# A change to a kernel

A Trainium2 kernel in Tile. Each change is traced through the code before it is run; then its result is given, and at the end why.

## The inputs

From the reference program:

~~~python
D_MODEL = 2048
BATCH = 1
SEQ = 512
DEPTH = 1
DEC_BATCH = 8
DEC_SEQ = 8
PAST_LEN = 512
PAGE_SIZE = 128
RET_HEADS = 4
RET_DK = 256
RET_DV = 256
RET_WIDTH = RET_HEADS * RET_DV
RET_CHUNK = 128
NSA_HEADS = 16
NSA_KV = 4
NSA_REP = NSA_HEADS // NSA_KV
HEAD_DIM = 64
NSA_WIDTH = NSA_HEADS * HEAD_DIM
CMP_LEN = 32
CMP_STRIDE = 16
CMP_HIDDEN = 256
SEL_BLK = 64
SEL_TOPK = 16
WINDOW = 512
WIN_QBLK = 128
SEL_QBLK = 32
SCALE = HEAD_DIM ** -0.5
D_MIX = RET_WIDTH + NSA_WIDTH
SPLITS = (RET_HEADS * RET_DK, RET_HEADS * RET_DK, RET_WIDTH, RET_WIDTH, NSA_WIDTH, 6 * NSA_KV * HEAD_DIM, 3 * NSA_HEADS)
D_IN = sum(SPLITS)
D_FF = 5632
CONV_W = 3
EPS = 1e-6
kernel_name = 'retnet_nsa_hymba_convffn_step'
_drawn_inputs = setup_inputs
def setup_inputs(seed: int = 0) -> dict:
    key = jax.random.key(seed)
    ks = iter(jax.random.split(key, 32))
    def nrm(shape, scale):
        return jax.random.normal(next(ks), shape, jnp.float32) * scale
    n_pages = PAST_LEN // PAGE_SIZE
    n_used = DEC_BATCH * n_pages
    n_pool = n_used + max(1, n_used // 4)
    win_buf = min(WINDOW, PAST_LEN)
    L = DEPTH
    return {
        'x_prompt': nrm((BATCH, SEQ, D_MODEL), 1.0),
        'x_sample': nrm((DEC_BATCH, DEC_SEQ, D_MODEL), 1.0),
        'cache_kv': nrm((L, n_pool, PAGE_SIZE, 4, NSA_KV, HEAD_DIM), 1.0),
        'cache_win': nrm((L, DEC_BATCH, win_buf, 2, NSA_KV, HEAD_DIM), 1.0),
        'state_ret': nrm((L, DEC_BATCH, RET_HEADS, RET_DK, RET_DV), 0.5),
        'state_conv': nrm((L, DEC_BATCH, CONV_W - 1, 2 * D_FF), 1.0),
        'page_table': jax.random.permutation(next(ks), n_pool)[:n_used].reshape(DEC_BATCH, n_pages).astype(jnp.int32),
        'g_attn': 1.0 + nrm((L, D_MODEL), 0.1),
        'w_in': nrm((L, D_MODEL, D_IN), D_MODEL ** -0.5),
        'q_norm': 1.0 + nrm((L, HEAD_DIM), 0.1),
        'k_norm_cmp': 1.0 + nrm((L, HEAD_DIM), 0.1),
        'k_norm_slc': 1.0 + nrm((L, HEAD_DIM), 0.1),
        'k_norm_win': 1.0 + nrm((L, HEAD_DIM), 0.1),
        'cmp_pe': nrm((L, 2, CMP_LEN, HEAD_DIM), 0.5),
        'cmp_w1': nrm((L, 2, CMP_LEN, HEAD_DIM, CMP_HIDDEN), (CMP_LEN * HEAD_DIM) ** -0.5),
        'cmp_b1': nrm((L, 2, CMP_HIDDEN), 0.01),
        'cmp_w2': nrm((L, 2, CMP_HIDDEN, HEAD_DIM), CMP_HIDDEN ** -0.5),
        'cmp_b2': nrm((L, 2, HEAD_DIM), 0.01),
        'ret_gn': 1.0 + nrm((L, RET_HEADS, RET_DV), 0.1),
        'w_out': nrm((L, D_MIX, D_MODEL), D_MIX ** -0.5),
        'g_ffn': 1.0 + nrm((L, D_MODEL), 0.1),
        'w_up': nrm((L, D_MODEL, 2 * D_FF), D_MODEL ** -0.5),
        'conv_w': nrm((L, CONV_W, 2 * D_FF), CONV_W ** -0.5),
        'conv_b': nrm((L, 2 * D_FF), 0.01),
        'w_down': nrm((L, D_FF, D_MODEL), D_FF ** -0.5),
    }
def setup_inputs(seed=0):
    import zlib
    import numpy as np
    out = dict(_drawn_inputs(seed))
    spreads = {}
    factors = {'q_norm': 3.494, 'k_norm_cmp': 8.0, 'cmp_b1': 8.0, 'cmp_b2': 8.0, 'conv_b': 8.0}
    for name, (base, spread) in spreads.items():
        noise = np.random.default_rng([zlib.crc32(name.encode()), seed]).standard_normal(out[name].shape)
        drawn = base * np.exp(spread * noise) if base else spread * noise
        out[name] = __import__('jax').numpy.asarray(drawn.astype(out[name].dtype))
    for name, factor in factors.items():
        out[name] = (out[name] * factor).astype(out[name].dtype)
    return out
~~~

## The kernel

This version passes the check below. Parts that the changes do not touch are left out, as marked.

~~~python
from collections import deque
from contextlib import ExitStack
import numpy as np
import concourse.bass as bass
from concourse import mybir
from concourse.bass import ds
F32 = mybir.dt.float32
F32R = mybir.dt.float32r
I32 = mybir.dt.int32
AF = mybir.ActivationFunctionType
ALU = mybir.AluOpType
AX = mybir.AxisListType
PSUM = bass.MemoryType.PSUM
DRAM = bass.MemoryType.DRAM
NT = 576
NP = 512
HB = 288
D_FF = 5632
EPS = 1e-6
FW = 594
XB = ((0, 2), (2, 2), (4, 4), (8, 4), (12, 4))
WAIT, NOW, PAUSE = object(), object(), object()
# ... lines 23 to 26 left out
class Stream:
# ... lines 28 to 35 left out
        self.late = None
        self.rest = []
        self.raw_bufs = raw_bufs
        self.ahead = ahead
        self.parts = {}
        self.last_use = {}
    def add(self, key, ap, shape, sub):
        if key not in self.raws:
            self.raws[key] = (ap, shape)
            self.raw_order.append(key)
        self.chunks.append((key, sub))
        self.last_use[key] = len(self.chunks) - 1
        return len(self.chunks) - 1
    def load(self, rows=None):
        key = self.raw_order[self.loaded]
        ap, shape = self.raws[key]
        t = self.k.wpool.tile([128] + list(shape), F32, name="raw", tag="raw", bufs=self.raw_bufs)
        rows = rows or shape[0]
        self.k.nc.sync.dma_start(out=t[:, :rows], in_=ap[:, :rows])
        if rows < shape[0]:
            self.rest.append((t[:, rows:], ap[:, rows:]))
        self.raw_tiles[key] = t
        self.loaded += 1
# ... lines 59 to 61 left out
    def _prep(self):
        key, sub = self.chunks[self.prepped]
        if key not in self.raw_tiles:
            self._lo()
        while key not in self.raw_tiles:
            self.load()
        src = sub(self.raw_tiles[key])
# ... lines 69 to 71 left out
            both = tile("whi", 64 + w)
# ... lines 73 to 75 left out
        else:
            hi, lo = self.parts[self.prepped] = (tile("whi", w), tile("wlo", w))
        self.k.nc.scalar.activation(hi, src, AF.Copy)
        self._lo()
        self.late = (hi, lo, src)
        self.prepped += 1
    def _lo(self):
        if self.late:
            hi, lo, src = self.late
# ... lines 85 to 87 left out
        done = sum(1 for q in self.raw_order[:self.loaded] if self.last_use[q] < self.split)
# ... lines 89 to 96 left out
    def prep_to(self, n):
        while self.prepped < min(len(self.chunks), n):
            self._prep()
        if self.prepped == len(self.chunks):
            self._lo()
# ... lines 102 to 104 left out
        self.written, self.read = {}, {}
        self.last = 0.0
        self.busy = []
    def issue(self, eng, outs, ins, cost, dma=0.0):
# ... lines 109 to 138 left out
class Engine:
    def __init__(self, eng, clock, name, cost):
        self._eng, self._clock, self._name, self._cost = eng, clock, name, cost
    def __getattr__(self, f):
# ... lines 143 to 146 left out
        def call(*a, **kw):
            dma = f == "dma_start"
            c = 0.0 if dma else self._cost(f, a, kw)
            outs = [kw["out"] if "out" in kw else a[0]] + [kw[n] for n in ("accum_out",) if n in kw]
# ... lines 151 to 207 left out
        self.pool, self.clock, self.bufs, self.rings = pool, clock, bufs, {}
    def tile(self, shape, dtype, name, tag=None, bufs=None):
        kw = {} if bufs is None else {"bufs": bufs}
        t = self.pool.tile(shape, dtype, name=name, **({} if tag is None else {"tag": tag}), **kw)
        ring = self.rings.setdefault(tag or name, deque())
        ring.append(t.tensor.name)
        if len(ring) > (bufs or self.bufs):
            old, c = ring.popleft(), self.clock
            c.read[t.tensor.name] = max(c.read.get(old, 0.0), c.written.get(old, 0.0))
        return t
class Thread:
    def __init__(self, gen, time, last):
        self.gen, self.time, self.last, self.eng, self.done = gen, time, last, "pe", False
class Kern:
# ... lines 222 to 224 left out
        self.threads = []
        self.flags = set()
        self.free = {}
        self.slots = {}
        self.held = set()
    def pool(self, es, name, bufs=1, **kw):
        return Pool(es.enter_context(self.tc.tile_pool(name=name, bufs=bufs, **kw)), self.clock, bufs)
    def spawn(self, gen, now=False, first=False):
        k = self.clock
        th = Thread(gen, k.last + 180, k.last)
        self.threads.insert(0, th) if first else self.threads.append(th)
        if now:
            self.step(th)
        return th
    def join(self, *ths):
        while not all(t.done for t in ths):
            yield WAIT
    def step(self, th):
        k = self.clock
        while True:
# ... lines 245 to 253 left out
            now = k.at["pe"]
# ... lines 255 to 280 left out
    def pump(self):
        k = self.clock.at
        for _ in range(6):
            if max(k["dve"], k["act"]) - k["pe"] > self.backlog:
                return
            for th in list(self.threads):
                if self.runs(th) and self.step(th):
                    break
            else:
                return
    backlog = 5000.0
    def until(self, ok):
        idle = 0
        while not ok():
            th = min(self.threads, key=lambda t: t.time)
            self.clock.at["pe"] = max(self.clock.at["pe"], th.time)
            idle = 0 if self.step(th) else idle + 1
            if idle > 2000 * (len(self.threads) + 1):
                raise RuntimeError("threads wait for what never comes")
# ... lines 300 to 308 left out
    def act(self, out, in_, func=AF.Copy, **kw):
        return self.nc.scalar.activation(out, in_, func, **kw)
    def sub(self, out, a, b):
        return self.nc.vector.tensor_tensor(out, a, b, ALU.subtract)
    def split(self, hi, lo, src):
        self.act(hi, src)
        self.sub(lo, src, hi.bitcast(F32))
    def split_ps(self, hi, lo, src, p):
        self.held.add(p.tensor.name)
        return self.spawn(self._split(hi, lo, src, p), first=True)
    def split_sb(self, hi, lo, src):
        return self.spawn(self._split(hi, lo, src), first=True)
    def _split(self, hi, lo, src, p=None):
# ... lines 322 to 327 left out
    def mm(self, out, l, r, start, stop, **kw):
        self.nc.tensor.matmul(out, l, r, start=start, stop=stop, **kw)
# ... lines 330 to 336 left out
    def z(self, name="z"):
        return self.zpool.tile([128, NT], F32, name=name, tag="z")
# ... lines 339 to 371 left out
    def zp(self):
        free = self.slot_free("zp")
        t = self.ps("zp")
        self.clock.read[t.tensor.name] = free
        return t
    @staticmethod
    def halves(ps):
        return ps.rearrange("p (a b) -> p a b", a=2)[:, :, :HB]
    @staticmethod
    def h2(t):
        return t.rearrange("p (a b) -> p a b", a=2)
    def dram(self, name, shape):
        return self.dpool.tile(list(shape), F32, name=name)
    def gemm(self, tiles, on_kt=None, before=None, ahead=None):
        outs = [self.zp() for _ in tiles]
        nq = len(tiles[0][0])
        for q in range(nq):
            parts = [self.st.get(t[0][q]) for t in tiles]
            for i in range(4):
                if before:
                    before(tiles[0][2][4 * q + i])
                for t, o, (hi, lo) in zip(tiles, outs, parts):
                    kt = t[2][4 * q + i]
                    ahi, alo = self.acts[kt] if t[3] is None else t[3][kt]
                    M = t[1]
                    first = q == 0 and i == 0
                    last = q == nq - 1 and i == 3
# ... lines 399 to 414 left out
    def add_tile(self, w, kts, c0, M, key):
        ids = []
        for h in range(len(kts) // 8):
            r = kts[8 * h] * 128
            ap = w[r:r + 1024, c0:c0 + M].rearrange("(k p) c -> p k c", p=128)
            for s in range(2):
                ids.append(self.st.add((key, c0, r), ap, (8, M), lambda t, s=s: t[:, 4 * s:4 * s + 4, :]))
        return ids
# ... lines 423 to 431 left out
    def consts(self, xp):
# ... lines 433 to 439 left out
        load = nc.gpsimd.dma_start
        load(out=rows[0:16], in_=v("g_ffn", 128))
        load(out=rows[16:24], in_=a["ret_gn"].rearrange("l h (r c) -> (l h r) c", c=128))
        load(out=rows[24:28], in_=a["cmp_b1"].rearrange("l c (r p) -> (l c r) p", p=128))
# ... lines 444 to 448 left out
        load(out=rows[34:66], in_=a["cmp_pe"].rearrange("l c (k t) d -> (l c k) (t d)", t=2))
        self.page = cp.tile([1, 32], I32, name="page")
        load(out=self.page, in_=a["page_table"].rearrange("b p -> (b p)").rearrange("(o n) -> o n", o=1))
        self.eps = cp.tile([128, 1], F32, name="eps")
        nc.vector.memset(self.eps, EPS)
        self.half = cp.tile([128, 2], F32, name="half")
# ... lines 455 to 459 left out
        self.vec = cp.tile([128, 82], F32, name="vec")
# ... lines 461 to 470 left out
        self.act(out, in_, AF.Sqrt, scale=1.0 / n, bias=self.eps[:in_.shape[0]])
        self.nc.vector.reciprocal(out, out)
    def x_start(self, xp):
        nc, a = self.nc, self.a
        self.xs, self.xT, self.xblock = [], [], {}
        for b, (k, n) in enumerate(XB):
            c = slice(128 * k, 128 * (k + n))
# ... lines 478 to 483 left out
            if b == 0:
                self.st.load(4)
                self.st.load(4)
# ... lines 487 to 492 left out
    def x_tile(self, kt):
        nc = self.nc
        b, i = self.xblock[kt]
# ... lines 496 to 499 left out
        if i == 0:
            if self.px:
                self.done(self.px)
            self.px = self.ps("fa")
# ... lines 504 to 511 stand in the diff
        self.act(xt[:, NP:], self.px[:, 64 * i:64 * i + 64])
        self.act(hi, xt, scale=g)
        nc.vector.scalar_tensor_tensor(lo, xt, g, hi.bitcast(F32), op0=ALU.mult, op1=ALU.subtract)
        self.acts[kt] = (hi, lo)
        dst = self.dram(f"xT{kt}", (128, NT))
        nc.gpsimd.dma_start(out=dst, in_=xt)
        self.xT.append(dst)
        for _ in range(2):
            if self.sums and kt:
                self.x_sum(*self.sums.pop(0))
    def x_sum(self, b, t):
        x, d = self.xs[b]
        src, o = (x[:, t], self.ss[:, t, b:b + 1]) if t < 4 else (d, self.ssd[:, b:b + 1])
        j = self.junk[t in (1, 4)][:src.shape[0], :src.shape[1]]
        if t in (1, 4):
            self.act(j, src, AF.Square, accum_out=o)
        else:
            self.nc.vector.scalar_tensor_tensor(j, src, 1.0, src, op0=ALU.mult, op1=ALU.mult, accum_out=o)
    def x_norm(self):
        nc = self.nc
        r = self.cpool.tile([128, 5], F32, name="xr")
        nc.vector.tensor_reduce(out=r[:, 0:4], in_=self.ss, axis=AX.X, op=ALU.add)
        nc.vector.tensor_reduce(out=r[:64, 4:5], in_=self.ssd, axis=AX.X, op=ALU.add)
# ... lines 535 to 537 left out
    def x_rstd(self, r):
# ... lines 539 to 541 left out
        self.act(self.rstd[:, :NP], p)
# ... lines 543 to 545 left out
    def ev(self, ps, M=128, scale=None):
# ... lines 547 to 554 left out
    def gates_done(self, ps):
        nc = self.nc
        z, t = self.z(), self.z("zl")
        tt = nc.vector.tensor_tensor
# ... lines 559 to 609 left out
    def norm_heads(self, z, g):
        sq = self.z("sq")
# ... lines 612 to 637 left out
        elif kind in ("k_cmp", "v_cmp"):
# ... lines 639 to 683 left out
        self.spawn(gen, now=True, first=True)
    def compress(self):
        nc, a = self.nc, self.a
        kv = a["cache_kv"][0].rearrange("n (p t) k g d -> n p t k (g d)", t=2)
        with ExitStack() as es:
# ... lines 689 to 711 left out
            order = [(c, s) for c in range(2) for s in range(9)]
# ... lines 713 to 718 left out
                w = [pool.tile([128, 16, 128], F32R, name=f"w1{i}", tag=f"w1{i}{ht}") for i in "hl"]
# ... lines 720 to 735 left out
            for c in range(2):
                for ch in range(3):
# ... lines 738 to 746 left out
                    if ch == 2:
                        while not (f"xc{c}0" in self.flags and f"xc{c}1" in self.flags):
                            yield WAIT
                        xr = [self.z("xr") for _ in range(2)]
# ... lines 751 to 775 left out
                    for ht in range(2):
                        while (c, ht) not in w1:
                            yield WAIT
                        whi, wlo = w1[c, ht]
# ... lines 780 to 802 left out
    def cmp_post(self, c, ch, hid, w2):
# ... lines 804 to 813 left out
        if c == 0:
            sq = self.z("sq")
# ... lines 816 to 886 left out
    def att_group(self, pool, st, g, dc, blk):
        nc = self.nc
        gp, gl = g // 2, g % 2
        hs = slice(64 * gl, 64 * gl + 64)
        def load(kind, n):
            ld = pool.tile([128, 512], F32, name="ld", tag="ld", bufs=3)
            if kind == "v":
                nc.sync.dma_start(out=ld[:, :256].rearrange("p (a b) -> p a b", a=4),
                                  in_=self.vs[n, gp].rearrange("p (a b) -> p a b", a=4)[:, :, hs])
            elif kind == "q":
                for s in range(2):
                    nc.sync.dma_start(out=ld[64 * s:64 * s + 64],
                                      in_=self.qs[2 * g + n // 2][64 * (n % 2):64 * (n % 2) + 64])
            else:
                for s in range(2):
                    nc.sync.dma_start(out=ld[64 * s:64 * s + 64], in_=self.ks[n, gp][hs])
            return ld
# ... lines 904 to 1001 left out
        pl = pool.tile([128, 512], F32R, name="pl", tag="pl", bufs=2)
# ... lines 1003 to 1036 left out
        self.spawn(self.att_values(pool, st, g, r, half, spans, P, m, ths), first=True)
# ... lines 1038 to 1052 left out
        self.act(m, m, scale=-1.0)
# ... lines 1054 to 1095 left out
        vb, ph, pl = st["c", g]
# ... lines 1097 to 1124 left out
            bias = pool.tile([128, 552 + 520], F32, name="bias")
# ... lines 1126 to 1128 left out
            gd = pool.tile([128, 3, 8], F32, name="gd")
# ... lines 1130 to 1147 left out
            def load(b, n, br):
                t = pool.tile([128, 4, 256], F32, name=f"r{n}", tag=f"r{n}", bufs=2)
                if br == 0:
                    for i in range(4):
                        r = nc.sync.value_load(self.page[0:1, 4 * b + i:4 * b + i + 1], min_val=0,
                                               max_val=a["cache_kv"].shape[1] - 1)
                        nc.sync.dma_start(out=t[:, i], in_=kv[ds(r, 1), :, 2 + n].rearrange("o p c -> (o p) c"))
                        yield PAUSE
                else:
                    nc.sync.dma_start(out=t, in_=win[b, :, :, n])
                st["r", n, br, b] = t
# ... lines 1159 to 1176 left out
    def dec_scores(self, pool, st, b, bias, qf, kn, gd, md):
# ... lines 1178 to 1183 left out
        late = []
# ... lines 1185 to 1221 left out
        self.spawn(self.dec_values(pool, st, b, P, m, late, mr, gd, md), first=True)
    def dec_bias(self, P, p, bias, m, br, hf, w):
# ... lines 1224 to 1226 left out
        add = lambda c0, c1, col: self.nc.vector.tensor_tensor_reduce(
# ... lines 1228 to 1233 left out
    def dec_values(self, pool, st, b, P, m, late, mr, gd, md):
# ... lines 1235 to 1237 left out
        mm = pool.tile([128, 3], F32, name="mm", tag="mm", bufs=2)
# ... lines 1239 to 1304 left out
    def ret_done(self, kind, h, half, ps):
# ... lines 1306 to 1311 left out
        if kind in "qk":
# ... lines 1313 to 1318 left out
            tt = nc.vector.tensor_tensor
# ... lines 1320 to 1356 left out
    def ret_head(self, pool, h, zeta, bm, xi, dmk, qx):
# ... lines 1358 to 1472 left out
        sq = [self.z("sq") for _ in range(2)]
# ... lines 1474 to 1513 left out
    def ret_samples(self, pool, h, fx, kd, sd, vd, bm, qx, ths):
# ... lines 1515 to 1562 left out
        nc.vector.tensor_tensor(t, od[0:64], t, ALU.add)
# ... lines 1564 to 1568 left out
        self.act(ss, ss, AF.Sqrt, scale=1.0 / 256, bias=self.eps[:64])
        yield "dve", ss
        nc.vector.reciprocal(ss, ss)
        nc.vector.tensor_scalar(t, t, ss, None, op0=ALU.mult)
# ... lines 1573 to 1581 left out
        yield from self.ret_gate(pool, h, od, NP)
    def ret_state(self, h, b, S, p, load_state):
        sn = self.z("sn")[:, :512]
        yield "dve", p
        self.nc.vector.scalar_tensor_tensor(sn, S[b].rearrange("p a b -> p (a b)"), GAM[h] ** 8, p,
                                            op0=ALU.mult, op1=ALU.add)
        self.done(p)
        self.nc.gpsimd.dma_start(out=self.a["ret_sample"][0, b, h].rearrange("(k p) e -> p k e", p=128),
                                 in_=sn.rearrange("p (k e) -> p k e", k=2))
# ... lines 1591 to 1597 stand in the diff
        queue.dma_start(out=x, in_=self.mix[:, kt])
        yield "act", lo
        self.act(hi, x)
        yield "dve", hi
        self.sub(lo, x, hi.bitcast(F32))
        self.mixs[kt] = (hi, lo)
    def mixed(self, kt):
        self.until(lambda: kt in self.mixs)
    def load_heads(self):
        for h in range(4):
            while not (f"mix{h}0" in self.flags and f"mix{h}{NP}" in self.flags):
                yield WAIT
            for e in range(2):
                self.spawn(self.load_mix(2 * h + e, self.nc.gpsimd), now=True)
            yield NOW
    def xload(self, ot, pool, tags):
        if ot < 16:
            x = pool.tile([128, NT], F32, name="xr", tag=tags[ot % 2])
            self.nc.sync.dma_start(out=x, in_=self.xT[ot])
            return x
    def part_done(self, ot, ps, x):
        h = self.z("hx")
        self.nc.vector.tensor_tensor(self.h2(h), self.halves(ps), self.h2(x), ALU.add)
# ... lines 1621 to 1646 stand in the diff
        pool = self.fpool
        self.cw = pool.tile([128, 4, 88], F32, name="cw")
        for j in range(4):
            t = self.z("cwr")
# ... lines 1651 to 1655 left out
            nc.vector.tensor_copy(self.cw[:, j], p[:, :88])
            yield 0
        self.prev = pool.tile([128, 88, 16], F32, name="prev")
        src = a["state_conv"][0].rearrange("b r (f p) -> f (b r) p", p=128)
        for i in range(11):
            t = self.z("pvr")
            for j in range(8):
                nc.sync.dma_start(out=t[16 * j:16 * j + 16, :128], in_=src[8 * i + j])
            yield t
            p = yield from self.want("fa")
# ... lines 1666 to 1730 stand in the diff
        d = self.dram(f"ct{f}{s}", (126, 128))
        nc.gpsimd.dma_start(out=d, in_=t)
        cols = slice((44 * s + f - n + 1) * 128, (44 * s + f + 1) * 128)
        d = d.rearrange("(k j) p -> k j p", j=7)[:, :n]
# ... lines 1735 to 1758 stand in the diff
        nc.sync.dma_start(out=a["y_sample"].rearrange("b t d -> (b t) d")[:, c], in_=yd)
        yield 0
    def run(self):
        tc, nc, a = self.tc, self.nc, self.a
        with ExitStack() as es:
            pool = lambda n: self.pool(es, n)
            self.dpool = es.enter_context(tc.tile_pool(name="scr", bufs=1, space=DRAM))
# ... lines 1766 to 1773 stand in the diff
            w_in, w_out, w_up, w_down = a["w_in"][0], a["w_out"][0], a["w_up"][0], a["w_down"][0]
            K16 = list(range(16))
            plan = []
            for kind in ("k_cmp", "v_cmp"):
# ... lines 1778 to 1785 left out
            for h in range(4):
                for kind, c0 in (("q", 0), ("k", 1024), ("v", 2048)):
                    for half in range(2):
                        plan.append(("ret", kind, (h, half), c0 + 256 * h + 128 * half))
            rg = [("ret", "g", (h, half), 3072 + 256 * h + 128 * half) for h in range(4) for half in range(2)]
            plan += rg
            pair = list(zip(plan, self.add_pair(w_in, K16, plan[0][3], plan[1][3], "in")))
            turned = K16[8:] + K16[:8]
# ... lines 1794 to 1806 stand in the diff
                self.consts(xp)
                self.x_start(xp)
                self.x_tile(0)
                self.x_tile(1)
                self.st.prep_to(1)
                self.x_tile(2)
                self.st.prep_to(2)
                norm = []
                def before(kt):
                    if kt == 12:
                        norm.append(self.x_norm())
                    if 3 <= kt + 2 < 16:
                        self.x_tile(kt + 2)
                    if kt == 15:
                        self.x_rstd(norm[0])
                    if kt % 4 < 2:
                        self.st.prep_to(2 * (kt // 4) + kt % 4 + 3)
                    elif kt % 4 == 2:
                        self.st._lo()
                first = self.gemm([(ids, 128, K16, None) for p, ids in pair], before=before, ahead=1)
                self.done(self.px)
                self.more_consts()
            mid = es.enter_context(ExitStack())
            self.ppool = self.pool(mid, "nsa", side="right")
# ... lines 1831 to 1842 left out
            self.mix = self.dram("mix", (128, 16, NT))
            for (p, ids), ps in zip(pair, first):
                self.add_post(self.kv_done(p[1], p[2], ps))
            self.spawn(self.background())
            self.mixs = {}
            def take(kt):
                if kt > 7:
                    self.spawn(self.load_mix(kt, nc.sync), now=True, first=True)
            for n, (p, ids) in enumerate(jobs):
                last = n == len(jobs) - 1
                if last:
                    self.until(lambda: "dec" in self.flags)
                    self.spawn(self.load_heads())
                ps, = self.gemm([(ids, 48 if p[0] == "gates" else 128, turned if last else K16, None)],
                                on_kt=take if last else None)
                if p[0] == "kv":
                    self.add_post(self.kv_done(p[1], p[2], ps))
                elif p[0] == "gates":
                    self.add_post(self.gates_done(ps))
                elif p[0] == "q":
# ... lines 1863 to 1865 left out
            x = [self.xload(ot, pp, ("cos", "sin")) for ot in range(2)]
            for ot in range(16):
                ps, = self.gemm([(outs[0][ot], 128, list(range(8, 16)), self.mixs)], before=self.mixed)
                self.part_done(ot, ps, x.pop(0))
# ... lines 1870 to 1934 stand in the diff
            ap = w[512 * c:512 * c + 512, 256 * o2:256 * o2 + 256].rearrange("(k p) c -> p k c", p=128)
            for s in range(2):
                ids.append(self.st.add(("down", c, o2), ap, (4, 256), lambda t, s=s: t[:, :, 128 * s:128 * s + 128]))
        return ids
def constants():
# ... lines 1940 to 1943 left out
    inv = f(1) / np.power(10000.0, ls.astype(np.float64)).astype(f)
    pos = np.concatenate([np.arange(NP), np.tile(NP + np.arange(8), 8)]).astype(f)
    ang = (pos[None] * inv[:, None]).astype(f).astype(np.float64)
# ... lines 1947 to 1976 left out
_INS = ['x_prompt', 'x_sample', 'cache_kv', 'cache_win', 'state_ret', 'state_conv', 'page_table', 'g_attn', 'w_in',
        'q_norm', 'k_norm_cmp', 'k_norm_slc', 'k_norm_win', 'cmp_pe', 'cmp_w1', 'cmp_b1', 'cmp_w2', 'cmp_b2',
        'ret_gn', 'w_out', 'g_ffn', 'w_up', 'conv_w', 'conv_b', 'w_down']
_OUTS = [('y_prompt', (1, 512, 2048)), ('y_sample', (8, 8, 2048)), ('kv_prompt', (1, 1, 512, 4, 4, 64)),
         ('kv_sample', (1, 8, 8, 4, 4, 64)), ('win_prompt', (1, 1, 512, 2, 4, 64)),
         ('win_sample', (1, 8, 512, 2, 4, 64)), ('ret_prompt', (1, 1, 4, 256, 256)),
         ('ret_sample', (1, 8, 4, 256, 256)), ('conv_prompt', (1, 1, 2, 11264)), ('conv_sample', (1, 8, 2, 11264))]
def kernel(**inputs):
# ... lines 1985 to 1991 stand in the diff
        aps[name] = nc.dram_tensor(name, x.shape, mybir.dt.from_np(x.dtype), kind="ExternalInput").ap()
    for name, shape in _OUTS:
        aps[name] = nc.dram_tensor(name, shape, F32, kind="ExternalOutput").ap()
# ... lines 1995 to 1997 left out
    return tuple(r.results[0][name] for name, _ in _OUTS)
~~~

## The check

Each version is built for the chip and then run in the instruction-level simulator with its race detector on. The run must end, and the outputs must be finite and agree with the reference within bounds. A version can fail by a data race, a semaphore race, a deadlock, NaN or inf, wrong values, a read of memory that it has not written, or a refusal by the build. The simulator fills memory that was never written with NaN and refuses most reads of bytes that still belong to an earlier tile. Tile gives a tile its slot at its first write; tiles of one tag take their slots in the order in which the code first writes them, while other ready work may be reordered; a deadlock over slots is found when the kernel is built. The race detector takes semaphore waits and drains, with what follows from them, as order. Queue order serves between TensorE's matmuls and transposes, except in the row-tile case below; on another engine it does not order a compute instruction's write after an earlier compute instruction's read, whatever the distance. It also counts as data races, when nothing orders them, two engines on one PSUM bank and 32-partition quadrant, reads included; two matmuls from different row tiles of one tiling mode into one bank and quadrant; and two Pool instructions in which different Q7 cores both read or both write the same 16 partitions, the cores being counted from each operand's start partition. A wait on an engine's compute instruction covers its earlier compute instructions. Most reads of SBUF or PSUM bytes last written under another tensor's name are refused, padding included.

## Change 1, to the kernel above

~~~diff
--- before.py
+++ after.py
@@ -504,8 +504,7 @@
             self.held.add(self.px.tensor.name)
             for n in range(XB[b][1]):
                 self.tr(self.px[:, 64 * n:64 * n + 64], d[:, 128 * n:128 * n + 128])
-        hi = self.apool.tile([128, NT], F32R, name=f"ah{kt}", tag=f"ah{kt}")
-        lo = self.apool.tile([128, NT], F32R, name=f"al{kt}", tag=f"al{kt}")
+        hi, lo = self.slot(kt)
         xt = self.z("xt")
         g = self.vec[:, kt:kt + 1]
         self.act(xt[:, :NP], p)
@@ -1591,7 +1590,10 @@
         if b + 3 < 8:
             load_state(b + 3)
     def slot(self, k):
-        return [self.apool.tile([128, NT], F32R, name=f"a{n}{k}", tag=f"a{n}{k}") for n in "hl"]
+        pool = self.apool if k < 8 else self.bpool
+        return [pool.tile([128, NT], F32R, name=f"a{n}{k}", tag=f"a{n}{k}") for n in "hl"]
+    def place(self, n, shape=(128, NT), name="pl"):
+        return self.apool.tile(list(shape), F32, name=name, tag=f"a{'hl'[n % 2]}{n // 2}")
     def load_mix(self, kt, queue):
         hi, lo = self.slot(kt)
         x = lo.bitcast(F32)
@@ -1621,26 +1623,42 @@
         self.nc.gpsimd.dma_start(out=self.xT[ot], in_=h)
     def out_done(self, ot, ps, x):
         nc = self.nc
-        h = self.hT[:, ot]
+        i = ot % 8
+        h = x
         nc.vector.tensor_tensor(self.h2(h), self.halves(ps), self.h2(x), ALU.add)
+        nc.gpsimd.dma_start(out=self.xT[ot], in_=h)
+        X = self.z("X")
+        nc.vector.scalar_tensor_tensor(X, h, self.vec[:, 16 + ot:17 + ot], self.rstd, op0=ALU.mult, op1=ALU.mult)
+        lo, hi = X[:, :HB], X[:, HB:]
+        if ot < 8:
+            t = self.z("T12")
+            self.sub(t[:, :HB], hi, lo)
+            self.operand("B11", i, lo)
+            self.operand("T1", i, t[:, :HB])
+            self.halfway = X, t
+        else:
+            X0, t = self.halfway
+            u = self.z("T34")
+            self.sub(t[:, HB:], hi, t[:, :HB])
+            self.operand("T2", i, t[:, HB:])
+            self.sub(u[:, :HB], hi, X0[:, HB:])
+            self.operand("T3", i, u[:, :HB])
+            self.operand("B21", i, lo)
+            self.operand("B22", i, hi)
+            self.sub(u[:, HB:], lo, t[:, HB:])
+            self.operand("T4", i, u[:, HB:])
         sq = self.z("sq")
         self.act(sq, h, AF.Square)
-        if ot == 0:
-            nc.vector.tensor_copy(self.ssq, sq)
-        else:
-            nc.vector.tensor_tensor(self.ssq, self.ssq, sq, ALU.add)
-    def split_h(self, kt, k):
-        hi, lo = self.slot(k)
-        g = self.vec[:, 16 + kt:17 + kt]
-        self.act(hi, self.hT[:, kt], scale=g)
-        self.nc.vector.scalar_tensor_tensor(lo, self.hT[:, kt], g, hi.bitcast(F32), op0=ALU.mult, op1=ALU.subtract)
-        self.acts[kt] = (hi, lo)
-    def second_norm(self):
+        if self.ssq is not None:
+            nc.vector.tensor_tensor(sq, self.ssq, sq, ALU.add)
+        self.ssq = sq
+    def operand(self, name, i, src):
+        hi, lo = self.B[name]
+        self.split(hi[:, i], lo[:, i], src)
+    def second_norm(self, inv):
         def use(i, r):
-            if i:
-                self.nc.vector.tensor_copy(self.rstd[:, NP:NT], r[:, 64:128])
-            else:
-                self.nc.vector.tensor_copy(self.rstd[:, :NP], r)
+            c, r = (slice(NP, NT), r[:, 64:128]) if i else (slice(0, NP), r)
+            self.nc.vector.tensor_tensor(self.rstd[:, c], r, inv[:, c], ALU.mult)
         yield from self.norms([self.ssq], NT, self.ones, 2048, use)
     def ffn_consts(self):
         nc, a = self.nc, self.a
@@ -1666,65 +1684,167 @@
             self.tr(p[:, :128], t[:, :128])
             nc.vector.tensor_copy(self.prev[:, 8 * i:8 * i + 8].rearrange("p a b -> p (a b)"), p[:, :128])
             yield 0
-        self.U = [[pool.tile([128, FW], F32, name=f"u{i}{s}") for s in range(2)] for i in range(2)]
-        for i in range(2):
+    PRODUCTS = (("B11", 0, True), ("T2", 2, True), ("T1", 1, True), ("T3", 2, False),
+                ("B21", 0, False), ("B22", 1, False), ("T4", 2, False))
+    PLACES = {"A21": (0, 10), "A22": (2, 8), "S2": (4,), "A12": (6,)}
+    def weights(self, f, name):
+        m, k = int(name[1]) - 1, int(name[2]) - 1
+        c = D_FF * m + 128 * f
+        src = self.w_up[1024 * k:1024 * k + 1024, c:c + 128].rearrange("(k p) c -> p k c", p=128)
+        if name == "A11":
+            t = self.wpool.tile([128, 8, 128], F32, name="raw", tag="raw", bufs=2)
+            self.nc.sync.dma_start(out=t, in_=src)
+            self.W[f, name] = [t[:, 4 * s:4 * s + 4] for s in range(2)]
+        else:
+            t = self.W[f, name] = self.block(f, name)
             for s in range(2):
-                nc.gpsimd.memset(self.U[i][s][:, 0:2], 0.0)
-        yield 0
-    def conv(self, f, s, ps):
+                self.nc.sync.dma_start(out=t[s], in_=src[:, 4 * s:4 * s + 4])
+    def block(self, f, name):
+        p = self.PLACES[name]
+        return [self.place(p[f % len(p)] + s, (128, 4, 128), name.lower()) for s in range(2)]
+    def wsum(self, f, name):
+        w = self.W
+        out, x, y, op = {"S1": ("A21", "A21", "A22", ALU.add), "S2": (None, "S1", "A11", ALU.subtract),
+                         "S3": ("A11", "A22", "S2", ALU.subtract), "S4": ("S2", "A12", "S2", ALU.subtract)}[name]
+        w[f, name] = w[f, out] if out else self.block(f, name)
+        for o, a, b in zip(w[f, name], w[f, x], w[f, y]):
+            self.nc.vector.tensor_tensor(o, a, b, op)
+    OPERAND = ("A11", "S2", "S1", "S3", "A12", "S4", "A22")
+    def first_parts(self, f, i):
+        self.parts = []
+        for src in self.W[f, self.OPERAND[i]]:
+            hi = self.wpool.tile([128, 4, 128], F32R, name="whi", tag="whi", bufs=4)
+            self.act(hi, src)
+            self.parts.append((hi, src))
+    def second_parts(self):
+        for n, (hi, src) in enumerate(self.parts):
+            lo = self.wpool.tile([128, 4, 128], F32R, name="wlo", tag="wlo", bufs=4)
+            self.sub(lo, src, hi.bitcast(F32))
+            self.parts[n] = hi, lo
+    def product(self, i, parts):
+        name, bank, first = self.PRODUCTS[i]
+        if i == 0:
+            self.Z = [self.zp()]
+        elif i == 1:
+            self.Z.append(self.zp())
+        o = self.Z[bank // 2][:, 512 * (bank % 2):512 * (bank % 2) + HB]
+        bhi, blo = self.B[name]
+        for n, (w, x) in enumerate(((0, bhi), (0, blo), (1, bhi))):
+            for kt in range(8):
+                self.mm(o, parts[kt // 4][w][:, kt % 4], x[:, kt], first and n == 0 and kt == 0,
+                        n == 2 and kt == 7, skip_group_check=True)
+                if kt % 2:
+                    self.pump()
+    def bank(self, b):
+        return self.Z[b // 2][:, 512 * (b % 2):512 * (b % 2) + HB]
+    def u_part(self, s, half, src):
+        tt = self.nc.vector.tensor_tensor
+        U, r = self.U[s], self.rstd
+        if half == 0:
+            tt(U[:, 2:2 + HB], src, r[:, :HB], ALU.mult)
+        else:
+            n = NP - HB
+            tt(U[:, 2 + HB:2 + NP], src[:, :n], r[:, HB:NP], ALU.mult)
+            d = U[:, NP + 2:FW].rearrange("p (b i) -> p b i", i=10)
+            tt(d[:, :, 2:10], src[:, n:].rearrange("p (b t) -> p b t", b=8),
+               r[:, NP:NT].rearrange("p (b t) -> p b t", b=8), ALU.mult)
+    def u_prev(self, f, s):
+        d = self.U[s][:, NP + 2:FW].rearrange("p (b i) -> p b i", i=10)
+        self.nc.gpsimd.tensor_copy(d[:, :, 0:2], self.prev[:, 44 * s + f].rearrange("p (b r) -> p b r", b=8))
+    def evict(self, f, i):
+        tt = self.nc.vector.tensor_tensor
+        if i == 0:
+            z = self.z("su")
+            self.s1, self.u2 = z[:, :HB], z[:, HB:]
+            self.act(self.s1, self.bank(0))
+        elif i == 1:
+            tt(self.u2, self.bank(2), self.s1, ALU.add)
+        elif i == 3:
+            u3 = self.z("u3")[:, :HB]
+            tt(u3, self.bank(2), self.s1, ALU.add)
+            tt(u3, self.bank(1), u3, ALU.add)
+            self.u_part(1, 1, u3)
+            self.u_prev(f, 1)
+        elif i == 4:
+            self.u_part(0, 0, self.bank(0))
+            self.u_prev(f, 0)
+        elif i == 5:
+            tt(self.u2, self.bank(1), self.u2, ALU.add)
+            self.u_part(0, 1, self.u2)
+        elif i == 6:
+            tt(self.s1, self.bank(2), self.s1, ALU.add)
+            self.u_part(1, 0, self.s1)
+    def tap(self, f, s):
+        U, c, w = self.U[s], 44 * s + f, self.cw
+        self.act(self.C[s], U[:, 2:FW], AF.Identity, scale=w[:, 2, c:c + 1], bias=w[:, 3, c:c + 1])
+    def taps(self, f, s):
+        t, U, c, w = self.C[s], self.U[s], 44 * s + f, self.cw
+        for j in range(2):
+            self.nc.vector.scalar_tensor_tensor(t, U[:, j:j + FW - 2], w[:, j, c:c + 1], t, op0=ALU.mult, op1=ALU.add)
+    def gate(self, f):
         nc = self.nc
-        c = 44 * s + f
-        U = self.U[f % 2][s]
-        r = self.rstd
-        tt = nc.vector.tensor_tensor
-        d = U[:, NP + 2:FW].rearrange("p (b i) -> p b i", i=10)
-        tt(U[:, 2:2 + HB], ps[:, :HB], r[:, :HB], ALU.mult)
-        tt(U[:, 2 + HB:2 + NP], ps[:, 512:512 + NP - HB], r[:, HB:NP], ALU.mult)
-        tt(d[:, :, 2:10], ps[:, 512 + NP - HB:512 + HB].rearrange("p (b t) -> p b t", b=8),
-           r[:, NP:NT].rearrange("p (b t) -> p b t", b=8), ALU.mult)
-        nc.gpsimd.tensor_copy(d[:, :, 0:2], self.prev[:, c].rearrange("p (b r) -> p b r", b=8))
+        A, B = self.C
+        g = self.z("g")
+        nc.vector.tensor_tensor(g[:, :NP], A[:, :NP], B[:, :NP], ALU.mult)
+        d = lambda t: bass.AP(tensor=t.tensor, offset=t[:, NP + 2:NP + 3].offset, ap=[t.ap[0], [10, 8], [1, 8]])
+        nc.vector.tensor_tensor(g[:, NP:NT].rearrange("p (b t) -> p b t", b=8), d(A), d(B), ALU.mult)
+        nc.gpsimd.dma_start(out=self.gd[:, f], in_=g)
+    def keep_tail(self, f, s):
+        U = self.U[s]
         if f % 7 == 0:
             self.cst[s] = self.fpool.tile([128, 18, 7], F32, name="cst", tag=f"cst{s}", bufs=1)
         tail = bass.AP(tensor=U.tensor, offset=U[:, NP:NP + 1].offset, ap=[U.ap[0], [10, 9], [1, 2]])
-        nc.gpsimd.tensor_copy(self.cst[s][:, :, f % 7].rearrange("p (k r) -> p k r", r=2), tail)
-        self.convs.add((f, s))
-    def gated(self, f):
-        nc = self.nc
-        w, C = self.cw, []
-        for s in range(2):
-            while (f, s) not in self.convs:
-                yield WAIT
-            U, c = self.U[f % 2][s], 44 * s + f
-            t = self.fpool.tile([128, FW - 2], F32, name="C", tag=f"C{s}", bufs=1)
-            yield "act", U
-            self.act(t, U[:, 2:FW], AF.Identity, scale=w[:, 2, c:c + 1], bias=w[:, 3, c:c + 1])
-            yield "dve", t
-            for j in range(2):
-                nc.vector.scalar_tensor_tensor(t, U[:, j:j + FW - 2], w[:, j, c:c + 1], t, op0=ALU.mult, op1=ALU.add)
-            if s == 0:
-                yield "act", t
-                self.act(t, t, AF.Silu)
-            C.append(t)
-        A, B = C
-        g = self.z("g")
-        yield "dve", A, B
-        nc.vector.tensor_tensor(g[:, :NP], A[:, :NP], B[:, :NP], ALU.mult)
-        d = lambda t: bass.AP(tensor=t.tensor, offset=t[:, NP + 2:NP + 3].offset, ap=[t.ap[0], [10, 8], [1, 8]])
-        nc.vector.tensor_tensor(g[:, NP:NT].rearrange("p (b t) -> p b t", b=8), d(A), d(B), ALU.mult)
-        hi = self.fpool.tile([128, NT], F32R, name="gh", tag="gh", bufs=5)
-        lo = self.fpool.tile([128, NT], F32R, name="gl", tag="gl", bufs=5)
-        yield "act", g
-        self.act(hi, g)
-        yield "dve", hi
-        self.sub(lo, g, hi.bitcast(F32))
-        self.gs[f] = (hi, lo)
+        self.nc.gpsimd.tensor_copy(self.cst[s][:, :, f % 7].rearrange("p (k r) -> p k r", r=2), tail)
+    def convolve(self, f, i):
+        if f < 0:
+            return
+        if i == 0:
+            self.tap(f, 0)
+        elif i == 1:
+            self.tap(f, 1)
+            self.taps(f, 0)
+            for s in range(2):
+                self.keep_tail(f, s)
+            if f % 7 == 6 or f == 43:
+                for s in range(2):
+                    self.spawn(self.tails(f, s))
+        elif i == 2:
+            self.act(self.C[0], self.C[0], AF.Silu)
+        elif i == 3:
+            self.taps(f, 1)
+            self.gate(f)
+    def before_slot(self, f, i):
+        self.evict(*((f, i - 1) if i else (f - 1, 6))) if f or i else None
+        parts = self.parts
+        n = (f, i + 1) if i < 6 else (f + 1, 0)
+        if n[0] < 44:
+            self.first_parts(*n)
+        self.convolve(f - 1, i)
+        if n[0] < 44:
+            self.second_parts()
+        else:
+            self.st.prep_to(2)
+        if i == 0:
+            self.wsum(f, "S3")
+        elif i == 2:
+            self.wsum(f, "S4")
+        elif i == 4 and f < 43:
+            self.wsum(f + 1, "S1")
+        elif i == 5 and f < 43:
+            self.wsum(f + 1, "S2")
+        if f < 43:
+            for name in ((), ("A11",), ("A21", "A22"), (), ("A12",), (), ())[i]:
+                self.weights(f + 1, name)
+        elif i in (1, 4):
+            self.st.load()
+        return parts
     def tails(self, f, s):
         nc, a = self.nc, self.a
         n = f % 7 + 1
         yield self.cst[s]
         p = yield from self.want("fa", hold=True)
         self.tr(p[:126, :128], self.cst[s].rearrange("p k j -> p (k j)"))
-        t = self.fpool.tile([126, 128], F32, name="ct", tag="ct", bufs=2)
+        t = self.z("ct")[:126, :128]
         yield "act", p
         self.act(t, p[:126, :128])
         self.done(p)
@@ -1735,24 +1855,39 @@
         for rows, dst in ((slice(0, 2), a["conv_prompt"][0, 0]),
                           (slice(2, 18), a["conv_sample"][0].rearrange("b r c -> (b r) c"))):
             nc.gpsimd.dma_start(out=dst[:, cols].rearrange("k (j p) -> k j p", p=128), in_=d[rows])
+    def load_gated(self, q):
+        name = ("B11", "T2", "T1", "T3", "B21", "B22", "T4")[q % 7]
+        hi, lo = [self.bpool.tile([128, 4, NT], F32R, name=name + n, tag=name + n) for n in "hl"]
+        x = lo.bitcast(F32)
+        for i in range(4):
+            self.nc.sync.dma_start(out=x[:, i], in_=self.gd[:, 4 * q + i])
+        for i in range(4):
+            yield "act", lo
+            self.act(hi[:, i], x[:, i])
+            yield "dve", hi
+            self.sub(lo[:, i], x[:, i], hi.bitcast(F32)[:, i])
+        for i in range(4):
+            self.gs[4 * q + i] = (hi[:, i], lo[:, i])
+    def load_h(self, ot):
+        t = self.hT[ot] = self.place(ot, name="hT")
+        self.nc.sync.dma_start(out=t, in_=self.xT[ot])
     def down_done(self, ot, ps, last):
-        nc = self.nc
-        h = self.h2(self.hT[:, ot])
-        nc.vector.tensor_tensor(h, self.halves(ps), h, ALU.add)
+        h = self.h2(self.hT[ot])
+        self.nc.vector.tensor_tensor(h, self.halves(ps), h, ALU.add)
         if last:
             self.spawn(self.store_y(ot))
     def store_y(self, ot):
         nc, a = self.nc, self.a
-        h = self.hT[:, ot]
-        yt = self.fpool.tile([128, 4, 128], F32, name="yt", tag="yt", bufs=2)
-        yd = self.fpool.tile([64, 128], F32, name="yd", tag="yd", bufs=2)
+        h = self.hT[ot]
         p = yield from self.want("fa")
         for t in range(4):
             self.tr(p[:, 128 * t:128 * t + 128], h[:, 128 * t:128 * t + 128])
+        yt = self.z("yt")[:, :512].rearrange("p (a b) -> p a b", a=4)
         self.act(yt, p.rearrange("p (a b) -> p a b", a=4))
         yield 0
         p = yield from self.want("fa")
         self.tr(p[:64, :128], h[:, NP:NT])
+        yd = self.z("yd")[:64, :128]
         nc.vector.tensor_copy(yd, p[:64, :128])
         c = slice(128 * ot, 128 * ot + 128)
         nc.sync.dma_start(out=a["y_prompt"][0, :, c].rearrange("(t p) c -> p t c", p=128), in_=yt)
@@ -1766,8 +1901,10 @@
             self.psum = es.enter_context(tc.tile_pool(name="ps", bufs=1, space=PSUM))
             self.cpool = pool("consts")
             self.wpool = pool("w")
+            self.zpool = self.pool(es, "zs", 8)
             self.apool = pool("acts")
-            self.zpool = self.pool(es, "zs", 8)
+            lower = es.enter_context(ExitStack())
+            self.bpool = self.pool(lower, "actsb")
             es.enter_context(tc.manual_schedule())
             self.acts = [None] * 16
             self.st = Stream(self, 2, 4)
@@ -1794,13 +1931,9 @@
             jobs = [(p, self.add_tile(w_in, turned if p is plan[-1] else K16, p[3],
                                       48 if p[0] == "gates" else 128, "in")) for p in plan[2:]]
             outs = [[self.add_tile(w_out, list(range(k, k + 8)), 128 * o, 128, "out") for o in range(16)]
-                    for k in (8, 0)]
-            ups, downs = [], []
-            for f in range(44):
-                ups.append([self.add_tile(w_up, K16, c, 128, "up") for c in (128 * f, D_FF + 128 * f)])
-                if f % 4 == 0 and f:
-                    downs.append(self.add_down(w_down, f // 4 - 1))
-            downs.append(self.add_down(w_down, 10))
+                    for k in (8,)]
+            late = {o: self.add_tile(w_out, K16[:8], 128 * o, 128, "out") for i in range(8) for o in (i, i + 8)}
+            self.w_up = w_up
             self.rstd = self.cpool.tile([128, NT], F32, name="rstd")
             with ExitStack() as xs:
                 xp = self.pool(xs, "xp", side="right")
@@ -1870,65 +2003,96 @@
                 x.append(self.xload(ot + 2, pp, ("cos", "sin")))
             self.drain()
             mid.close()
-            self.finish(es, outs[1], ups, downs)
+            lower.close()
+            self.finish(es, late, w_down)
     def background(self):
         yield from self.compress()
         yield from self.attend()
         yield from self.decode()
         yield from self.retention()
-    def finish(self, es, outs, ups, downs):
+    def finish(self, es, outs, w_down):
         nc, a = self.nc, self.a
         self.fpool = self.pool(es, "ffn", side="right")
-        self.hT = self.fpool.tile([128, 16, NT], F32, name="hT")
-        self.ssq = self.fpool.tile([128, NT], F32, name="ssq", tag="C0", bufs=1)
+        self.bpool = self.pool(es, "big", side="right")
         self.spawn(self.ffn_consts())
-        self.cst = [None, None]
-        x = [self.xload(ot, self.fpool, ("x0", "C1")) for ot in range(2)]
-        K16 = list(range(16))
-        for ot in range(16):
-            free = (lambda kt: kt < 7 and self.split_h(kt + 8, kt)) if ot == 15 else None
-            ps, = self.gemm([(outs[ot], 128, K16[:8], self.mixs)], on_kt=free, before=self.mixed)
-            self.out_done(ot, ps, x.pop(0))
-            x.append(self.xload(ot + 2, self.fpool, ("x0", "C1")))
-            if ot < 8:
-                self.split_h(ot, ot + 8)
-        self.split_h(15, 7)
-        norm = self.spawn(self.second_norm(), first=True)
-        self.gs, self.convs = {}, set()
+        self.cst, self.ssq, self.W = [None, None], None, {}
+        self.B = {name: [self.bpool.tile([128, 8, HB], F32R, name=name + n, tag=name + n) for n in "hl"]
+                  for name, _, _ in self.PRODUCTS}
+        order = [o for i in range(8) for o in (i, i + 8)]
+        def xload(n):
+            if n < 16:
+                x = self.z("xr")
+                nc.sync.dma_start(out=x, in_=self.xT[order[n]])
+                return x
+        def free(kt):
+            if kt == 0:
+                self.weights(0, "A11")
+                self.weights(0, "A21")
+            elif kt == 1:
+                self.weights(0, "A22")
+            elif kt == 3:
+                self.weights(0, "A12")
+            elif kt == 6:
+                self.U = [self.place(12 + s, (128, FW), "u") for s in range(2)]
+                for U in self.U:
+                    nc.gpsimd.memset(U[:, 0:2], 0.0)
+            elif kt == 7:
+                self.C = [self.place(14 + s, (128, FW - 2), "C") for s in range(2)]
+                self.first_parts(0, 0)
+                self.second_parts()
+                self.wsum(0, "S1")
+                self.wsum(0, "S2")
+        x = xload(0)
+        for n, ot in enumerate(order):
+            last = n == 15
+            ps, = self.gemm([(outs[ot], 128, list(range(8)), self.mixs)], on_kt=free if last else None,
+                            before=self.mixed)
+            nx = xload(n + 1)
+            self.out_done(ot, ps, x)
+            x = nx
+        inv = self.z("inv")
+        nc.vector.reciprocal(inv, self.rstd)
+        norm = self.spawn(self.second_norm(inv), first=True)
+        self.gs, self.hT = {}, {}
+        self.gd = self.dram("gd", (128, 44, NT))
+        self.st = Stream(self, 2, 4)
+        downs = [[self.add_tile(w_down, list(range(8 * c, 8 * c + 8)), 128 * ot, 128, "down") for ot in range(16)]
+                 for c in range(5)]
+        downs.append([[j] for j in self.add_down(w_down, 10)])
         win = a["win_sample"].rearrange("l b t k g d -> (l b) t (k g d)")
-        rest = None
         for f in range(44):
-            for s in range(2):
-                ps, = self.gemm([(ups[f][s], 128, K16, None)])
-                if f == 0 and s == 0:
-                    self.until(lambda: norm.done and not self.threads)
-                self.conv(f, s, ps)
-                if s == 0:
-                    self.until(lambda: rest is None or rest.done)
-                    rest = self.spawn(self.gated(f), first=True)
-            if f % 7 == 6:
-                for s in range(2):
-                    self.spawn(self.tails(f, s))
+            for i in range(7):
+                if f == 0 and i == 4:
+                    self.until(lambda: norm.done)
+                parts = self.before_slot(f, i)
+                self.product(i, parts)
+                if f == 43 and i in (0, 1):
+                    self.spawn(self.load_gated(i), now=True)
             if 2 <= f < 18:
                 b, t = (f - 2) // 2, 252 * (f % 2)
                 nc.gpsimd.dma_start(out=win[b, t:t + 252],
                                     in_=a["cache_win"][0, b, 8 + t:260 + t].rearrange("t k g d -> t (k g d)"))
-            if f % 4 == 0 and f:
-                self.down(f // 4 - 1, downs)
-        self.until(lambda: rest.done)
-        for s in range(2):
-            self.spawn(self.tails(43, s))
-        self.down(10, downs)
+        self.evict(43, 6)
+        for i in range(4):
+            self.convolve(43, i)
+        self.down(downs)
         self.drain()
-    def down(self, c, downs):
-        acts = [self.gs[4 * c + i] for i in range(4)]
-        first = [[0, 1]] if c == 10 else [[0], [1]]
-        for ots in first + [[ot] for ot in range(2, 16)]:
-            tiles = self.gemm([([downs[c][ot]], 128, [0, 1, 2, 3], acts) for ot in ots])
-            for ot, ps in zip(ots, tiles):
-                self.down_done(ot, ps, c == 10)
-        for i in range(4):
-            self.gs.pop(4 * c + i)
+    def down(self, downs):
+        nq = 2
+        for ot in range(2):
+            self.load_h(ot)
+        for c in range(6):
+            kts = list(range(8 * c, min(8 * c + 8, 44)))
+            self.until(lambda: kts[-1] in self.gs)
+            for ots in ([[0, 1]] if c == 5 else [[0], [1]]) + [[ot] for ot in range(2, 16)]:
+                tiles = self.gemm([(downs[c][ot], 128, kts, self.gs) for ot in ots])
+                for ot, ps in zip(ots, tiles):
+                    self.down_done(ot, ps, c == 5)
+                    if c == 0 and ot + 2 < 16:
+                        self.load_h(ot + 2)
+                if ots[-1] in (3, 7) and nq < 11:
+                    self.spawn(self.load_gated(nq), now=True)
+                    nq += 1
     def add_down(self, w, c):
         ids = []
         for o2 in range(8):
@@ -1985,7 +2149,7 @@
     import concourse.bacc as _bacc
     import concourse.tile as _tile
     from concourse.bass_utils import run_bass_kernel_spmd as _run
-    nc = _bacc.Bacc("TRN2", target_bir_lowering=False, num_devices=1)
+    nc = _bacc.Bacc("TRN2", target_bir_lowering=False, num_devices=1, dynamic_dma_scratch_size=8192)
     arrays, aps = {}, {}
     for name, x in [(n, np.ascontiguousarray(inputs[n])) for n in _INS] + list(constants().items()):
         arrays[name] = x
~~~

### Trace

1. Hunks in order.
- `x_tile`, `slot`, `place`: tags ah/al 0–7 stay in `apool`, 8–15 move to `bpool`; `place(n)` reuses tag `a{h,l}{n//2}`.
- `out_done`, `operand`, `second_norm`: h in place in a `z` tile, stored to `xT[ot]`; split operands `B[name]` [128,8,288]; `ssq` chained through `z` tiles; `rstd` rescaled by `inv`.
- `weights` to `before_slot`: seven-product up projection in two `zp` tiles; tags raw, whi, wlo; `U`, `C` in `place(12..15)`; g goes to DRAM `gd`.
- `tails`, `store_y`: ct, yt, yd become `z` tiles. `load_gated`, `load_h`: new loads.
- `run`, `finish`, `down`: pool order, new stream, six down chunks; scratch 8192.

2. Algebra. lo/hi are token columns 0:288 and 288:576; k-half 1 is ot<8, k-half 2 is ot≥8. B11=lo1, B12=hi1, B21=lo2, B22=hi2. T1=B12−B11, T2=B22−T1, T3=B22−B12, T4=`lo - t[:, HB:]`=B21−T2. S1=A21+A22, S2=S1−A11, S3=A22−S2=A11−A21, S4=A12−S2.
Products: P1=A11·B11 (bank 0), P6=S2·T2 (bank 2), P5=S1·T1 (bank 1), S3·T3 (adds to bank 2), A12·B21 (bank 0), S4·B22 (bank 1), A22·T4 (bank 2).
- C11 = P1+A12·B21: `u_part(0, 0, bank(0))`, correct.
- u2=P1+P6; C12=u2+P5+S4·B22: `evict` i=5, correct.
- u3=P1+P6+P7+P5=C22: i=3, correct.
- C21=P1+P6+P7+A22(B21−T2): the standard form subtracts A22(T2−B21), which is the same. Correct.

3. PSUM flags. Banks 0 and 1 are columns 0 and 512 of `Z[0]`, separate 2 KiB banks given the 1024-wide `zp` that `halves` implies. Each bank gets one `start` per f, on its first product; the Trainium skill's page "PSUM — Partial Sum Buffer" states that the clear covers only the containing bank, that the last flag leaves bits set, and that a synchronised mid-group read is allowed. Later products therefore accumulate. N=288 ≤ 512. Each `evict` instruction has at most one PSUM input. ScalarE reads bank 0 only (i=0), VectorE reads it at i=4, with matmul writes of product 4 between them as tracked dependencies.

4. In-place weight sums. Is a source overwritten before its split? `first_parts`/`second_parts` for slot i+1 run in `before_slot(f,i)`.
- A11(f) is split at (f−1,6); S3 overwrites it at (f,0). S2 read A11 at (f−1,5).
- S2 is split at (f,0), read by S3 at (f,0), overwritten by S4 at (f,2), and S4 is split at (f,4). The next `block` for S2 on place 4 comes at (f,5).
- S1 (on A21) is split at (f,1). A21(f+1) loads at (f,2) on the other parity: f=0 uses 0,1; f=1 uses 10,11.
- A22(f) is split at (f,5); A22(f+1) alternates 2,3 and 8,9.
- A12(f) is read by S4 at i=2 and split at i=3; the reload on places 6,7 is at i=4.
Each writer follows the last traced reader.

5. Rings. whi/wlo with 4 slots: two tiles for the current product and two for the next. At the last out gemm (n=15), the stream's two chunks plus `first_parts(0,0)` make four. raw with 2 slots: A11(0) is loaded at kt=0; A11(f+1) loads at (f,1) while S3(f) lives until (f,2). At f=43, `st.load()` at i=1 takes the free slot, and at i=4 takes S3(43)'s. The `ahead` logic of `st.get` is left out.

6. `free(kt)` against `mixs`. kt=0: places 0,1 = ah0, al0; kt=1: places 2,3 = ah1, al1; kt=3: places 6,7 = ah3, al3; kt=6: 12,13; kt=7: 14,15 and S2 on 4,5. Each tag belongs to a k-tile ≤ kt. The `on_kt` call site is left out; `take` reusing slot kt in the same hook needs it after kt's matmuls. The tags grow from 2304 to 2376 bytes for U, which is legal since a tag is sized to its largest tile.

7. `z` ring, 8 slots, through the out loop. Trace order per pair: xr(odd), X0, T12, sq, xr(even), X1, T34, sq, xr. X0 is last read at `self.sub(u[:, :HB], hi, X0[:, HB:])`, five allocations later. T12 and `sq` are each last read four allocations later. No tile outlives eight of these allocations. `ffn_consts` adds `cwr`, `pvr` tiles; the worst distance is five, leaving a margin of two or three. `pvr` is one per loop trip of `ffn_consts`, and how often `pump` steps it is left out.

8. `z` ring in the FFN loop. Per f: su (i=1), g and u3 (i=3, 4). `su` lives to (f+1,0): two allocations, plus two `ct` at most. `inv` and the last `sq` live until `second_norm` ends, forced at (0,4); only su and the norm's own tiles intervene, unless `ffn_consts` is still running. `self.prev` is needed at (0,4) by `u_prev`, and only `norm.done` is awaited, where the old code also waited for no threads. Sixteen gemms and four products of pumping precede it for about 15 PSUM-bound steps; `pump` returns on backlog, so this is likely, not proven.

9. U and C, single-buffered. U[1](f) is written at (f,4) and (f+1,0); U[0] at (f,5), (f,6). Reads for f: `tap` s=0 at (f+1,0), `tap` s=1, `taps` s=0, tails at (f+1,1), `taps(f,1)` at (f+1,3). The next write is (f+1,4). All columns 0:594 are written: memset 0:2, 2:514, and 8×10 from 514. For f=43, `evict(43, 6)` precedes the four `convolve` calls. `cst`: `tails` is spawned at f%7=6 and the new `cst` object is assigned seven slots later; the thread reads `self.cst[s]` late, with 84 pumps available in between.

10. Scale. X = h·g·rstd1; U multiplies by rstd2·inv = rstd2/rstd1, so the product is h·g·rstd2. `inv` reads `rstd` before `use` writes it, and all X reads are traced earlier.

11. Down. `load_gated(0)` at (43,0) takes tags B11 after product 0; `load_gated(1)` takes T2 after product 1; they read `gd` 0..7, long written. q=2..10 are spawned two per chunk; chunk c needs q ≤ 2c+1, spawned in chunk c−1. q=7 (B11) is spawned in c=2 while q=0 died in c=0. q=10 reads `gd` 40..43 after `gate(43)`. Shapes 4×576 = 8×288. For c=5, `kts`=40..43, nq=1, weight rows 5120..5631. `load_h(ot)` on places 0..15: 12–15 follow `convolve(43,3)`. `xT[ot]` is written by gpsimd DMA and read by sync DMA through a tracked DRAM tile. The lo tile is DMA-filled as F32 and then rewritten element-wise in place under one name.

12. Space in the FFN phase, per partition: B 14×9216 = 129,024; z 8×2304 = 18,432; `apool` 12×2304+4×2376 ≈ 37,200; raw 8,192; whi+wlo ≥ 16,384; cw 1,408, prev 5,632, cst 1,008; rstd 2,304, vec 328. Sum ≈ 219,900 against 229,376−8,192 = 221,184. About 1,300 bytes remain for the other constants (identity, ones) and any wider whi from `64 + w`; those lines are left out, so the total cannot be closed. The halved scratch and the move of ct, yt, yd into `z` fit a budget sized to this limit. The halved descriptor ring serves gpsimd DMAs of 128 rows; the Trainium skill does not say what count overflows it.

13. Forecast. No printed line yields a certain fault. Possible ones, by order met: SBUF refusal at build (step 12, unclosed), a `z` slot deadlock or late `prev` (steps 7, 8), then added rounding from the seven-product form. The riskiest new access is the mid-group read of bank 2 followed by accumulation, closed by `first and n == 0 and kt == 0` with `first` false for T3 and T4. A pass is the likeliest result.

Verdict before the run: it passes the check (chance of passing: 62 in 100).

### Result

The version read memory that it had not written, or went out of bounds.

~~~text
RuntimeError: Attempt to read data for sbuf tensor prev_17158 (id: 2038) accessed memory that's potentially conflicting with
  - S1_15927 (line 211, 
~~~

## Trying a fix

Step 8 found this: `u_prev` reads `prev_17158` while `ffn_consts` may still be filling it, and those bytes last belonged to `S1_15927`; the message is cut after `line 211`. The wait precedes `xload(0)`.

~~~diff
--- before.py
+++ after.py
@@ -2043,4 +2043,5 @@
                 self.wsum(0, "S1")
                 self.wsum(0, "S2")
+        self.until(lambda: not self.threads)
         x = xload(0)
         for n, ot in enumerate(order):
~~~

After `self.drain()` the only thread is `ffn_consts`, so all eleven `pvr` groups reach `prev` before the output loop. No `xr`, `sq` or `su` is live then, so its `z` tiles only recycle finished slots. No tile is added, so space is unchanged. What remains is what the first fault hid: the gated reloads and the rounding of seven products. Chance of passing: 72 in 100.

The patched version passed the check.

The run confirms that tracing all of `ffn_consts` before `xload(0)` removes the refusal; it was not run on a chip. The patch cures the fault. It gives up stepping these constants during the output loop. If the refused read is the first one, of column 44, at least six `pvr` trips were unfinished, and how many more rests on left-out lines.

## Why change 1 failed

The rule comes from the message and the check's text: most reads of bytes that still belong to another tile are refused. Tile records dependencies as the code is traced, so no wait makes a read wait for a write traced later. Before the change, `norm.done and not self.threads` ahead of the first `conv` protected these lines. On a chip (not run) nothing orders the copy before the read, so stale bytes could enter the sample convolution history.

The trace in hindsight. Step 8 reached the place, then set the risk aside as "likely, not proven", and step 13 still forecast a pass. The printed code gave no guarantee: `pump` returns when `max(k["dve"], k["act"]) - k["pe"] > self.backlog`, and the change loads `out_done` with VectorE and ScalarE work. The step also never worked out that the first read, `u_prev(0, 1)`, needs column 44, which trip i=5 of the eleven trips i=0 to 10 writes. Step 13 should have ranked the removed wait above the space sum of step 12.

Step 7 said "the worst distance is five"; `h = x`, for every `ot` but the first and the last, is last read by the Square into `sq`, seven allocations after its `xload`. That is still within eight slots, but without the "margin of two or three" that the step claimed. The patched version no longer steps `ffn_consts` in the output loop, so its pass does not test that competition for `z` slots. Change 1 itself got through the build, where a lack of space or a deadlock over slots is found, so neither suspicion was a fault under the check.

To carry over. When a change weakens a wait on spawned threads, list every tile those threads fill and find the line that forces each write to be traced before its first read. Opportunistic stepping such as `pump` does not close that question.
